# A change to a kernel

A Trainium2 kernel in raw Bass. Each change is traced through the code before it is run; then its result is given, and at the end why.

## The inputs

From the reference program:

~~~python
D_MODEL = 1024
BATCH = 1
SEQ = 1024
DEPTH = 1
N_MIXERS = 3
RMS_EPS = 1e-6
BLOCK = 128
NEG = -1e30
SWA_HEAD_DIM = 64
SWA_HEADS = D_MODEL // SWA_HEAD_DIM
SWA_KV_HEADS = SWA_HEADS // 8
SWA_GROUP = SWA_HEADS // SWA_KV_HEADS
WINDOW = 128
SB_HEAD_DIM = 64
SB_HEADS = D_MODEL // SB_HEAD_DIM
RET_QK_DIM = 256
RET_HEADS = D_MODEL // RET_QK_DIM
RET_V_DIM = 2 * RET_QK_DIM
D_FF = 4 * D_MODEL
N_A = len(range(0, DEPTH, N_MIXERS))
N_B = len(range(1, DEPTH, N_MIXERS))
N_C = len(range(2, DEPTH, N_MIXERS))
GRID_W = 64
CTX_LEN = 256
MLA_HEADS = 8
QK_NOPE = 64
QK_ROPE = 32
QK_DIM = QK_NOPE + QK_ROPE
V_DIM = 64
Q_LORA = 384
KV_LORA = 256
ROPE_THETA = 10000.0
Q_BLOCK = 128
F_GROUPS = 4
F_GROUP_DIM = 128
D_F = F_GROUPS * F_GROUP_DIM
OFF_Q = 0
OFF_KV = OFF_Q + Q_LORA
OFF_KPE = OFF_KV + KV_LORA
OFF_F = OFF_KPE + QK_ROPE
OFF_GA = OFF_F + D_F
OFF_GB = OFF_GA + D_MODEL
N_IN = OFF_GB + D_MODEL
N_EXPERTS = 16
D_EXPERT = 512
CAPACITY_FACTOR = 2
EPS = 1e-6
def setup_inputs(seed=0):
    out = dict(first_inputs(seed))
    for name, value in second_inputs(seed + 1).items():
        if name != "x":
            out[name + "_2"] = value
    return out
def setup_inputs(seed=0):
    import zlib
    import numpy as np
    out = dict(_drawn_inputs(seed))
    spreads = {}
    factors = {'attn_norm': 5.4,
     'mlp_norm': 3.021,
     'final_norm': 2.885,
     'swa_sinks': 2.858,
     'ctx_2': 8.0,
     'c_ctx_2': 8.0,
     'b_mod_2': 4.457,
     'norm1_g_2': 8.0,
     'q_a_norm_g_2': 8.0,
     'kv_a_norm_g_2': 8.0,
     'w_q_up_2': 4.603,
     'q_norm_g_2': 8.0,
     'k_norm_g_2': 8.0,
     'norm2_g_2': 8.0}
    for name, (base, spread) in spreads.items():
        noise = np.random.default_rng([zlib.crc32(name.encode()), seed]).standard_normal(out[name].shape)
        drawn = base * np.exp(spread * noise) if base else spread * noise
        out[name] = __import__('jax').numpy.asarray(drawn.astype(out[name].dtype))
    for name, factor in factors.items():
        out[name] = (out[name] * factor).astype(out[name].dtype)
    return out
~~~

## The kernel

This version passes the check below. Parts that the changes do not touch are left out, as marked.

~~~python
import itertools
from contextlib import ExitStack
import numpy as np
import concourse.bass as bass
from concourse import mybir
F32 = mybir.dt.float32
F32R = mybir.dt.float32r
U32 = mybir.dt.uint32
ALU = mybir.AluOpType
ACT = mybir.ActivationFunctionType
AX = mybir.AxisListType
P = 128
T = 1024
TC = 256
TA = T + TC
EPS = 1e-6
KB = 1024
MLA_SCALE = 96.0 ** -0.5
O_CONST = 0
O_RING = 7 * KB
N_RAW, N_HL = 3, 4
O_HL = O_RING + N_RAW * 4 * KB
O_X = O_HL + N_HL * 8 * KB
O_U = O_X + 32 * KB
O_V = O_U + 64 * KB
# ... lines 26 to 29 left out
    def wait_ge(self, sem, value):
        if self.met.get(id(sem), 0) < value:
            self.met[id(sem)] = value
            self.e.wait_ge(sem, value)
class Steps:
    def __init__(self, sem):
        self.sem, self.value, self.taken = sem, {}, 0
    def plan(self, *steps):
        for s in steps:
            assert s not in self.value, s
            self.value[s] = len(self.value) + 1
# ... lines 41 to 44 left out
    def one(self, *step):
        self.taken += 1
        assert self.value[step] == self.taken, (step, self.value[step], self.taken)
        return self.sem, 1
class Loads:
    def __init__(self, sem):
        self.sem = sem
    def at(self, n):
        return self.sem, 16 * n
class Stage:
    def __init__(self, sem, name, pool=True):
# ... lines 56 to 61 left out
def f(ap):
    return ap.bitcast(F32)
def mm3(e, o, l, r, first, last, skip=False):
    e.matmul(o, l[0], r[0], start=first, stop=False, skip_group_check=skip)
    e.matmul(o, l[0], r[1], start=False, stop=False, skip_group_check=skip)
    return e.matmul(o, l[1], r[0], start=False, stop=last, skip_group_check=skip)
def _program(nc, A, out, ctx):
    def sem(name):
        return ctx.enter_context(nc.semaphore(name))
    base = (nc.sbuf_base + 31) // 32 * 32
    ctx.enter_context(nc.sbuf_tensor("arena", [P, ARENA // 4], F32))
    psum = ctx.enter_context(nc.psum_tensor("psum", [P, 8, 512], F32))
    def at(name, shape, off, dt=F32):
        return nc.alloc_sbuf_tensor_at(name, [P] + list(shape), dt, offset=base + off)
    def pair(name, shape, off_hi, off_lo):
        return at(name + "_hi", shape, off_hi, F32R), at(name + "_lo", shape, off_lo, F32R)
    def bank(b, lo=0, hi=512):
        return psum[:, b, lo:hi]
    def two(b, c0=0, c1=1024):
        return psum[:, b:b + 2, :].rearrange("p b n -> p (b n)")[:, c0:c1]
    def half(i):
        return slice(512 * i, 512 * i + 512)
# ... lines 84 to 90 left out
    small = at("small", [128], O_CONST + 5120)
# ... lines 92 to 98 left out
    EPSV = vec[:, 112:113]
    INV1024, INV384, INV256 = vec[:, 113:114], vec[:, 114:115], vec[:, 115:116]
    INV_EPS, EPSEPS = vec[:, 117:119], vec[:, 119:120]
    GQD, GKD, GQK = vec[:, 124:125], vec[:, 125:126], vec[:, 126:127]
    consts, vec_in = Loads(sem("consts_in")), Loads(sem("vec_in"))
# ... lines 104 to 107 left out
    turn = [0]
    def next_banks(n=1, but=()):
        b = turn[0]
        while b + n > 8 or set(but) & set(range(b, b + n)):
            b = (b + 1) % 8
        turn[0] = (b + n) % 8
        return b
    emptied = {}
    def claim(pe, b, n=1):
        for i in range(b, b + n):
            for mark in emptied.pop(i, ()):
                pe.wait_ge(*mark)
    def hand_over(b, n, *marks):
        for i in range(b, b + n):
            emptied[i] = marks
    class Raw:
# ... lines 124 to 128 left out
        def landed(self):
            return w_in[self.slot].at(self.load)
        def buf(self):
            return w_raw[self.slot][:, 0:self.width]
# ... lines 133 to 139 stand in the diff
    w_raw += [at(f"rawx{i}", [1024], O_X + 4 * i * KB) for i in range(8)]
    w_in = [Loads(sem(f"raw_in{i}")) for i in range(N_RAW + 23)]
# ... lines 142 to 147 left out
    def lo_mark(t):
        return w_lo, t + 1
    def tile(name, i, done, width=1024):
        tiles.append(Tile(name, i, width, done))
        return len(tiles) - 1
# ... lines 153 to 156 left out
    def sum_tile(src, ready, done, place, width=1024):
        t = tile(None, None, done, width)
        tiles[t].src, tiles[t].ready = src, ready
        put(t, place)
        return t
    def place_tiles(t0, t1, ring, few=0):
# ... lines 163 to 170 stand in the diff
        for mark in x.before:
            sp.wait_ge(*mark)
        issued[x.slot] = issued.get(x.slot, 0) + 1
        assert issued[x.slot] == x.load
        sp.e.dma_start(x.buf(), A[x.name][x.i]).then_inc(w_in[x.slot].sem, 16)
# ... lines 176 to 181 left out
        src, (hi, lo) = x.src, w_hl[x.place]
        if not x.side:
            return src, hi[:, 0:x.width], lo[:, 0:x.width]
        both = hi[:, 0:2 * x.width].rearrange("p (k s c) -> p k s c", s=2, c=x.side)
        return src.rearrange("p (k c) -> p k c", c=x.side), both[:, :, 0, :], both[:, :, 1, :]
    def make_hi(act, upto):
        while made["hi"] <= min(upto, len(tiles) - 1 - whole):
            x = tiles[made["hi"]]
            for mark in x.ready:
                act.wait_ge(*mark)
            if x.place_before is not None:
                act.wait_ge(*tiles[x.place_before].done)
            for mark in resume_at.get(made["hi"], ()):
                act.wait_ge(*mark)
            src, hi, _ = parts_of(x)
            act.e.activation(hi, src, ACT.Copy).then_inc(w_hi, 1)
            made["hi"] += 1
    def make_lo(dve, upto):
        while made["lo"] <= min(upto, len(tiles) - 1 - whole):
            x = tiles[made["lo"]]
            dve.wait_ge(w_hi, made["lo"] + 1)
            src, hi, lo = parts_of(x)
            dve.e.tensor_tensor(lo, src, f(hi), ALU.subtract).then_inc(w_lo, 1)
            made["lo"] += 1
    def use(pe, t):
        pe.wait_ge(w_lo, t + 1)
        return w_hl[tiles[t].place]
    def cols(w, k, n):
        return w[0][:, k * n:(k + 1) * n], w[1][:, k * n:(k + 1) * n]
    def ch(t, k, c0=0, c1=1024):
        return t[0][:, k, c0:c1], t[1][:, k, c0:c1]
    class Norm:
        def __init__(self, name, sg, n, sq, inv, width=T, slot=0, but=(), scale=None, col=0):
# ... lines 215 to 220 left out
        def plan_banks(self, but=()):
            self.b = next_banks(self.banks, but)
        def buf(self, k):
            return self.sq[1 + k % (len(self.sq) - 1) if k else 0][:, 0:self.w]
        def square(self, act, k, x, *marks):
# ... lines 226 to 230 left out
            scale = 1.0 if self.scale is None else self.scale[:, k:k + 1]
# ... lines 232 to 247 left out
        def root(self, act, *marks):
# ... lines 249 to 251 left out
            act.e.activation(st[:, self.slot, self.col], psum[:, self.b_sum, 0:self.nb], ACT.Sqrt,
                             bias=EPSV).then_inc(*self.s.act.one(self.name, "sd"))
# ... lines 254 to 280 left out
    class NormH(Norm):
# ... lines 282 to 296 left out
        def square_half(self, act, i, x, *marks):
# ... lines 298 to 302 left out
            scale = 1.0 if self.scale is None else self.scale[:, k:k + 1]
# ... lines 304 to 364 left out
    U = pair("U", [8, 1024], O_U, O_U + 32 * KB)
# ... lines 366 to 373 left out
    zeros = at("zeros", [512], O_V + 16 * KB, F32R)
# ... lines 375 to 399 left out
        for dst, src in ((ident, "ident"), (ones, "ones"), (gq, "gq"), (gk, "gk"), (rope, "rope")):
# ... lines 401 to 455 left out
        for _ in range(24):
# ... lines 457 to 492 left out
    B_T, B_O = (0, 1), (kv_b[2], kv_b[3])
# ... lines 494 to 584 left out
        tiles[T_Q[j]].done = sw.pe("q", j, 1)
# ... lines 586 to 601 left out
        src = bank(B_T[i]).rearrange("p (n h d) -> p n h d", n=4, h=2)
# ... lines 603 to 608 left out
            pool.e.dma_start(bS[z][:], A["bias"][z]).then_inc(bias_in[z].sem, 16)
# ... lines 610 to 618 left out
                pool.e.dma_start(bS[(j + 3) % 2][:], A["bias"][j + 3]).then_inc(bias_in[(j + 3) % 2].sem, 16)
# ... lines 620 to 960 left out
    turn[0] = 2
# ... lines 962 to 968 left out
        tiles[T_SO[n]].done = so.pe(n, 1)
# ... lines 970 to 1131 left out
        T_S.append(sum_tile(S_X[s].buf(), (S_X[s].landed() if y is None else ml.dve("S", s),), step_done(s),
                            S_PLACES[s % 4]))
# ... lines 1134 to 1550 left out
        dve.e.tensor_tensor(x.buf(), x.buf(), y.buf(), op).then_inc(*ml.dve.one("S", s))
# ... lines 1552 to 1631 left out
                e.tensor_tensor(buf(h, 0), buf(h, 0), buf(h, j), ALU.add).then_inc(*ml.dve.one(name, "add", h, j))
# ... lines 1633 to 1696 left out
    x1_out = [Loads(sem(f"x1_out{i}")) for i in range(4)]
    r1_out = Loads(sem("r1_out"))
    fn = Stage(sem, "final_norm", pool=False)
    g_b = [2, 4, 6, 0]
# ... lines 1701 to 1734 left out
    def project(pe, gs, i, ks=range(8)):
# ... lines 1736 to 1807 left out
    def final_dve(dve):
# ... lines 1809 to 1819 left out
            u_lo(dve, n - 1)
        u_lo(dve, 15)
# ... lines 1822 to 1851 stand in the diff
                pool.wait_ge(*x2_mark(k, h))
            pool.e.dma_start(A["x1s"][:, k, :], X[:, k, :]).then_inc(x1_out[k // 2].sem, 16)
        pool.wait_ge(*fn.pe("sums", 0))
# ... lines 1855 to 1871 stand in the diff
            if g:
                act.wait_ge(*fo.dve("fo", g - 1))
            act.e.activation(f2nd[:], bank(g_b[g] + 1), ACT.Copy).then_inc(*fo.act.one("second", g))
        def hi(g):
            act.wait_ge(*fo.dve("fold", g))
            if g > 1:
                act.wait_ge(*fo.pe("chan", g - 2))
            act.e.activation(FF[g % 2][0][:], ff[g % 2][:], ACT.Copy).then_inc(*fo.act.one("hi", g))
            for s in range(2):
                if g:
# ... lines 1882 to 1937 stand in the diff
            x, a, b = ff[g % 2], bank(g_b[g]), f2nd
            dve.wait_ge(*fo.act("second", g))
            if g > 1:
                dve.wait_ge(*fo.act("alt", g - 2, 1))
# ... lines 1942 to 1944 left out
            if g:
                dve.wait_ge(*fo.dve("fold", g - 1))
            e.tensor_tensor(fe[:, 1:512], a[:, 1:512], b[:, 511:0:-1], ALU.add).then_inc(*fo.dve.one("fe", g))
            e.tensor_tensor(fo_[:, 1:512], a[:, 1:512], b[:, 511:0:-1], ALU.subtract).then_inc(*fo.dve.one("fo", g))
# ... lines 1949 to 1957 left out
        def lo(g):
            dve.wait_ge(*fo.act("hi", g))
            e.tensor_tensor(FF[g % 2][1][:], ff[g % 2][:], f(FF[g % 2][0][:]), ALU.subtract).then_inc(
# ... lines 1961 to 1993 stand in the diff
        lo(1)
        make_lo(dve, T_DFT[1])
        z_lo(0)
        fold(2)
# ... lines 1998 to 2052 stand in the diff
    csq = [at(f"csq{i}", [256], O_V + (32 + i) * KB) for i in range(2)]
    ctmp = [at(f"ctmp{i}", [256], O_V + (34 + i) * KB) for i in range(2)]
    cdg = at("cdg", [2, P], O_V + 36 * KB)
    gbs = [at(f"gb{i}", [1024], O_V + (40 + 4 * i) * KB) for i in range(2)]
    tsb = [at(f"tsb{i}", [1024], O_V + (48 + 4 * i) * KB) for i in range(2)]
    ctx_in = Loads(sem("ctx_in"))
    ts_out = [Loads(sem(f"ts_out{i}")) for i in range(2)]
    gb = Stage(sem, "gate_b", pool=False)
    gmraw = [at(f"gmraw{i}", [512], O_V + (16 + 2 * i) * KB) for i in range(4)]
# ... lines 2062 to 2070 stand in the diff
            gb.act.plan(*[("nc", "sq", k) for k in range(8)])
            gb.dve.plan(*[("nc", "add", k) for k in range(1, 8)])
# ... lines 2073 to 2087 stand in the diff
        if j == 4:
            for k in range(8):
                gb.dve.plan(("ct", k))
                gb.act.plan(("ch", k))
                gb.dve.plan(("cl", k))
# ... lines 2093 to 2109 stand in the diff
    def gate_mods_in(pool, j):
        for i in range(4):
            if j:
                pool.wait_ge(*gb.dve("mod", 60 + 4 * j + i))
            pool.e.dma_start(gmraw[i][:], A["w_mod"][64 + 4 * j + i]).then_inc(gmraw_in[i].sem, 16)
# ... lines 2115 to 2130 left out
    def gates_b_act(act):
        for j in range(8):
            if j == 1:
                act.wait_ge(*gsrow_in.at(1))
                act.e.activation(gsrow[:], gsrow[:], ACT.Silu).then_inc(*gb.act.one("silu"))
                for k in range(8):
                    nc_.square(act, k, cT[:, k, :], ctx_in.at(1))
            make_hi(act, T_GB[j] + 3)
# ... lines 2139 to 2147 stand in the diff
            if j == 4:
                for k in range(8):
# ... lines 2150 to 2168 stand in the diff
                dve.wait_ge(*gb.pe("nc", "row"))
                for k in range(8):
# ... lines 2171 to 2174 left out
                    dve.wait_ge(*gb.act("ch", k))
                    dve.e.scalar_tensor_tensor(HCl[k // 4][:, k % 4, :], ctmp[k % 2][:], CSH1[:, k:k + 1], f(HC[:, k, :]),
                                               ALU.add, ALU.subtract).then_inc(*gb.dve.one("cl", k))
            if j:
# ... lines 2179 to 2184 stand in the diff
                nc_.sums(pe)
# ... lines 2186 to 2208 stand in the diff
    ks = [at(f"ks{i}", [TA], O_X + (8 + 5 * i) * KB) for i in range(2)]
    ss, kss, qeps, rk, rk2 = (small[:, a:b] for a, b in ((0, 80), (80, 90), (90, 98), (98, 108), (108, 118)))
# ... lines 2211 to 2213 left out
    ga_out = [Loads(sem(f"ga_out{i}")) for i in range(2)]
# ... lines 2215 to 2243 left out
    tiles[T_KPE].side = 32
# ... lines 2245 to 2324 left out
    def turn_rotary_keys(pe):
        claim(pe, kt_b, 2)
        for n in range(10):
            if n % 4 == 0:
                pe.wait_ge(*la.act("kp", n // 4))
            m = pe.e.transpose(two(kt_b)[:, 64 * n:64 * n + 64], kpT[0:64, n * P:n * P + P], ident[0:64, 0:64])
# ... lines 2331 to 2337 stand in the diff
                act.wait_ge(*la.pe("q", k, i))
                if (k, i) == (2, 0):
                    for s in range(2):
                        act.wait_ge(*ts_out[s].at(4))
                act.e.activation(cq[k][0][:, half(i)], bank(la_b["q", k, i]), ACT.Copy, scale=GQA[:, k:k + 1]).then_inc(
# ... lines 2343 to 2348 left out
        for k in range(2):
            make_hi(act, T_KVA[k] + 3)
            for i, (c0, c1) in enumerate(K_COLS):
                b = bank(la_b["k", k, i], 0, c1 - c0)
                act.wait_ge(*la.pe("k", k, i))
                act.e.activation(ck[0][:, k, c0:c1], b, ACT.Copy, scale=GKVA[:, k:k + 1]).then_inc(
# ... lines 2355 to 2357 left out
        for i, (c0, c1) in enumerate(K_COLS):
            act.wait_ge(*la.pe("kp", i))
            act.e.activation(kpT[0:64, c0:c1], psum[0:64, kp_b[i], 0:c1 - c0], ACT.Copy).then_inc(
                *la.act.one("kp", i))
    def latent_dve(dve):
# ... lines 2363 to 2383 left out
        dve.e.tensor_scalar(qeps, psum[:, sum_b, 0:8], EPS, 96 * EPS, ALU.add, ALU.mult).then_inc(*la.dve.one("qeps"))
        dve.e.tensor_copy(rk, psum[:, sum_b, 8:18]).then_inc(*la.dve.one("msk"))
        dve.wait_ge(*la.pe("kpt"))
        dve.e.tensor_reduce(kpe[:], two(kt_b)[:, 0:640].rearrange("p (n h e) -> p n e h", n=10, h=2), AX.X, ALU.add).then_inc(
# ... lines 2388 to 2497 left out
        act.e.activation(rk, rk, ACT.Sqrt, bias=EPSV).then_inc(*hd.act.one("rootk"))
# ... lines 2499 to 2531 left out
        act.e.activation(d, s, ACT.Copy, scale=rk[:, n:n + 1]).then_inc(*hd.act.one("v", n))
# ... lines 2533 to 2596 left out
        (d, s), hi = v_copy(n, 1), v_copy(n, 0)[0]
# ... lines 2598 to 2609 left out
        pool.e.tensor_tensor(D, D, cos, ALU.mult).then_inc(*hd.pool.one(*step("cos")))
# ... lines 2611 to 2648 left out
    S = psum[:, 0:5, :].rearrange("p b n -> p (b n)")
# ... lines 2650 to 2775 left out
        D, nb, _ = heads_of(who)
# ... lines 2777 to 2859 left out
        scale = 1.0
# ... lines 2861 to 2980 left out
                dve.e.tensor_tensor(lo[:], bank(t_bank("turn", n)), f(hi[:]), ALU.subtract).then_inc(
                    *at_s.dve.one("turn", n))
# ... lines 2983 to 3020 left out
    turn[0] = 2
# ... lines 3022 to 3032 left out
        T_AO.append(tile("w_ao", j, mg.pe("ao", j, 1), 512))
# ... lines 3034 to 3096 left out
            pool.e.dma_start(tsl[j % 3][:], A["ts"][j]).then_inc(ts_in[j % 3].sem, 16)
# ... lines 3098 to 3212 left out
        hi, lo = XS[n % 2]
# ... lines 3214 to 3222 left out
            e.tensor_tensor(mask, ident[:, 0:8], ident[:, 32:40], ALU.add).then_inc(*rt.dve.one("two"))
# ... lines 3224 to 3227 left out
            e.tensor_tensor(SDC[:], ident[:, 0:72], ident[:, 0:72], ALU.subtract).then_inc(*rt.dve.one("zero"))
# ... lines 3229 to 3355 left out
        scale = r4[:, r:r + 1] if r < 8 else 1.0
# ... lines 3357 to 3461 left out
        for _ in range(n):
# ... lines 3463 to 3548 left out
            steps(("turn" if steps == moe.pe.plan else "xe", 0, h))
# ... lines 3550 to 3711 left out
        def scale(e_, c0=0, c1=1024):
# ... lines 3713 to 3837 left out
    with nc.Block() as block:
        @block.sync
        def _(e):
# ... lines 3841 to 3850 left out
        def _(e):
# ... lines 3852 to 3856 left out
        def _(e):
# ... lines 3858 to 3862 left out
        def _(e):
# ... lines 3864 to 3868 left out
        def _(e):
# ... lines 3870 to 3875 left out
def constants():
# ... lines 3877 to 3890 left out
    r = np.concatenate([np.cos(ang), np.sin(ang) * sgn], -1).astype(np.float32)
    c["rope"] = np.ascontiguousarray(r.reshape(8, 128, 64).transpose(1, 0, 2))
# ... lines 3893 to 3899 stand in the diff
    so[0] = 1 - 2 * (np.arange(256) % 2)
    c["dft_t"] = np.ascontiguousarray(np.stack([np.concatenate([y[0:128], y[128:256], z[0:128], z[128:256]], 1)
# ... lines 3902 to 3904 left out
def lay_out(x, attn_norm, mlp_norm, final_norm, swa_w_qkv, swa_sinks, swa_w_o, mlp_w_up, mlp_w_down,
# ... lines 3906 to 3909 left out
    def cols(w, n):
        k, m = w.shape
        return np.ascontiguousarray(
            w.reshape(k // 128, 128, m // n, n).transpose(2, 1, 0, 3).reshape(m // n, 128, k // 128 * n))
# ... lines 3914 to 3946 left out
    r["w_ga"], r["w_gb"] = cols(w[:, 1184:2208], 128), cols(w[:, 2208:3232], 128)
    r["w_qup"] = cols(w_q_up_2[0], 256)
# ... lines 3949 to 3955 stand in the diff
    u = w_e_up_2[0].reshape(16, 4, 2, 128, 512).transpose(0, 1, 3, 2, 4).reshape(16, 4, 128, 1024)
    d = w_e_down_2[0].reshape(16, 4, 128, 1024)
# ... lines 3958 to 3961 left out
def kernel(**inputs):
# ... lines 3963 to 3965 left out
    arrays, A = {}, {}
    for name, a in lay_out(**{k: np.asarray(v) for k, v in inputs.items()}).items():
        arrays[f"in_{name}"] = a
        A[name] = nc.dram_tensor(f"in_{name}", a.shape, F32, kind="ExternalInput").ap()
    for name, shape in SCRATCH.items():
        A[name] = nc.dram_tensor(name, shape, F32, kind="Internal").ap()
# ... lines 3972 to 3975 left out
~~~

## The check

Each version is built for the chip and then run in the instruction-level simulator with its race detector on. The run must end, and the outputs must be finite and agree with the reference within bounds. A version can fail by a data race, a semaphore race, a deadlock, NaN or inf, wrong values, a read of memory that it has not written, or a refusal by the build. The simulator fills memory that was never written with NaN and refuses most reads of bytes that still belong to an earlier tile.

## Change 1, to the kernel above

~~~diff
--- before.py
+++ after.py
@@ -133,7 +133,7 @@
     class Tile:
         def __init__(self, name, i, width, done):
             self.name, self.i, self.width, self.done, self.side = name, i, width, done, 0
-            self.raw, self.src, self.ready = None, None, ()
+            self.raw, self.src, self.ready, self.folded = None, None, (), None
     tiles = []
     w_raw = [at(f"raw{i}", [1024], O_RING + i * 4 * KB) for i in range(N_RAW)]
     w_raw += [at(f"rawe{i}", [1024], O_V + 4 * i * KB) for i in range(15)]
@@ -163,8 +163,12 @@
         for t in range(t0, t1):
             x = tiles[t]
             x.raw = Raw(x.name, x.i, x.width, ring[(t - t0) % len(ring)])
-            x.raw.freed.append(lo_mark(t))
-            x.src, x.ready = x.raw.buf(), (x.raw.landed(),)
+            if x.folded:
+                x.raw.freed.append(x.folded[1])
+                x.src, x.ready = x.folded[0], (x.folded[1],)
+            else:
+                x.raw.freed.append(lo_mark(t))
+                x.src, x.ready = x.raw.buf(), (x.raw.landed(),)
             put(t, few if t == few else t % few if few else (t - T_Q[7] - 1) % N_HL)
     issued = {}
     def load_raw(sp, x):
@@ -1822,30 +1826,33 @@
         dve.wait_ge(*fn.act("sd1", 0))
         dve.e.reciprocal(r1, s1).then_inc(*fn.dve.one("r1"))
     ff = [at(f"ff{i}", [1024], O_V + 4 * i * KB) for i in range(2)]
-    Yr = ff
     FF = [pair(f"FF{i}", [1024], O_V + (16 + 8 * i) * KB, O_V + (20 + 8 * i) * KB) for i in range(2)]
     Z = [pair(f"Z{i}", [1024], o, o + 4 * KB) for i, o in enumerate((O_V + 32 * KB, O_V + 48 * KB))]
-    cd = pair("cd", [256], O_V + 40 * KB, O_V + 41 * KB)
-    cdr = at("cdr", [256], O_V + 42 * KB)
+    Z64 = pair("Z64", [4, 96], O_V + 8 * KB, O_V + 10 * KB)
+    w64r = at("w64r", [1024], O_V + 12 * KB)
+    cd = pair("cd", [130], O_V + 40 * KB, O_V + 40 * KB + 544)
+    cdr = at("cdr", [422], O_V + 40 * KB + 1088)
+    C_E, C_64 = 130, 322
     fe = at("fe", [512], O_V + 43 * KB)
     fo_ = at("fo", [512], O_V + 45 * KB)
     alt = [at(f"alt{i}", [P], O_V + 47 * KB + 512 * i) for i in range(2)]
-    f2nd, p2nd = at("f2nd", [512], O_V + 56 * KB), at("p2nd", [512], O_V + 58 * KB)
-    gx, ex, y512 = small[:, 96:108], small[:, 108:120], small[:, 120:124]
-    Y = pair("Y", [4, 1024], O_X, O_X + 16 * KB)
-    cd_in = Loads(sem("cd_in"))
+    f2nd = at("f2nd", [512], O_V + 56 * KB)
+    gx, ex, nE, y512 = small[:, 96:108], small[:, 108:117], small[:, 117:120], small[:, 120:123]
+    FA = pair("FA", [2, 512], O_X, O_X + 4 * KB)
+    FB = pair("FB", [2, 512], O_X + 8 * KB, O_X + 12 * KB)
+    M64 = at("M64", [512], O_X + 16 * KB, F32R)
+    W64 = at("W64", [1024], O_X + 18 * KB, F32R)
+    B_E, B_E64, B_64 = g_b[1] + 1, g_b[3] + 1, g_b[3]
+    cd_in, w64_in = Loads(sem("cd_in")), Loads(sem("w64_in"))
     fo = Stage(sem, "fourier", pool=False)
     fo.act.plan(("cd",))
-    fo.dve.plan(("cd",), ("zero", 0), ("zero", 1))
-    fo.pe.plan(("f", 0), ("f", 1), ("f", 2), ("e", 0), ("chan", 0), ("e", 1), ("chan", 1), ("f", 3), ("pos", 0), ("e", 2),
-               ("chan", 2), ("pos", 1), ("e", 3), ("chan", 3), ("pos", 2), ("pos", 3))
-    turn[0] = g_b[0]
+    fo.dve.plan(("cd",), ("zero", 0), ("zero", 1), ("z64",))
+    fo.pe.plan(("f", 0), ("f", 1), ("f", 2), ("chan", 0), ("chan", 1), ("f", 3), ("e", 0), ("pos", 0), ("chan", 2),
+               ("chan", 3), ("e", 1), ("e", 2), ("pos", 1), ("pos", 2))
     T_F = [tile("w_f", g, fo.pe("f", g)) for g in range(4)]
-    T_DFT = [tile("dft_t", c, fo.pe("pos", 3)) for c in range(2)]
+    T_DFT = [tile("dft_t", c, fo.pe("pos", 2)) for c in range(2)]
     def f_mark(g):
         return fo.pe("f", g)
-    def y_mark(g):
-        return fo.dve("ylo", g)
     def four_pool(pool):
         for k in (4, 5, 6, 7, 0, 1, 2, 3):
             for h in range(2):
@@ -1855,17 +1862,30 @@
         pool.e.dma_start(cdr[:], A["dft_c"]).then_inc(cd_in.sem, 16)
         pool.wait_ge(*fn.dve("r1"))
         pool.e.dma_start(A["r1s"].rearrange("a (b p) -> p (a b)", p=P), r1, allow_slow_non_contiguous=True).then_inc(r1_out.sem, 16)
-    for what, g in (("second", 0), ("second", 1), ("hi", 0), ("hi", 1), ("second", 2), ("e", 0), ("z", 0), ("e", 1),
-                    ("hi", 2), ("z", 1), ("second", 3), ("p2", 0), ("e", 2), ("hi", 3), ("z", 2), ("yhi", 0),
-                    ("p2", 1), ("e", 3), ("z", 3), ("yhi", 1), ("p2", 2), ("yhi", 2), ("p2", 3), ("yhi", 3)):
+        pool.e.dma_start(w64r[0:96], A["w_f64"]).then_inc(w64_in.sem, 16)
+    for what, g in (("second", 0), ("second", 1), ("hi", 0), ("hi", 1), ("second", 2), ("z", 0), ("z", 1), ("hi", 2),
+                    ("second", 3), ("e", 0), ("hi", 3), ("z", 2), ("z", 3), ("w64", 0), ("a", 0), ("b", 0), ("e", 1),
+                    ("e", 2), ("a", 1), ("b", 1), ("a", 2)):
         fo.act.plan((what, g), *([("alt", g, 0), ("alt", g, 1)] if what == "hi" else []))
     for what, g in (("fold", 0), ("fold", 1), ("lo", 0), ("lo", 1), ("z", 0), ("fold", 2), ("z", 1), ("lo", 2),
-                    ("fold", 3), ("lo", 3), ("y", 0), ("z", 2), ("ylo", 0), ("y", 1), ("z", 3), ("ylo", 1), ("y", 2),
-                    ("ylo", 2), ("y", 3), ("ylo", 3)):
+                    ("fold", 3), ("lo", 3), ("z", 2), ("z", 3), ("a", 0), ("b", 0), ("w64", 0), ("a", 1), ("b", 1),
+                    ("a", 2)):
         if what == "fold":
             fo.dve.plan(("fe", g), ("fo", g), ("fold", g))
         else:
             fo.dve.plan((what, g))
+    def z_views(g, x):
+        z = Z[g // 2][x][:].rearrange("p (b n h c) -> p b n h c", b=2, n=4, h=2)[:, :, :, g % 2, :]
+        b = psum[:, g_b[g]:g_b[g] + 2, 0:264].rearrange("p b (n c) -> p b n c", c=66)
+        return z, b[:, :, :, 0:64]
+    def z64_views(g, x):
+        z = Z64[x][:].rearrange("p n (r c) -> p n r c", r=3)[:, :, :, g]
+        b = psum[:, g_b[g], 0:264].rearrange("p (n c) -> p n c", c=66)[:, :, 64:65]
+        return z, b.to_broadcast([P, 4, 3])
+    def cos_rows(i):
+        if i < 2:
+            return slice(0, P), bank(g_b[2 * i]), FA[0][:, i, :]
+        return slice(0, 96), bank(B_64), M64[:]
     def four_act(act):
         def second(g):
             act.wait_ge(*f_mark(g))
@@ -1882,56 +1902,74 @@
                     act.wait_ge(*fo.act("alt", g - 1, s))
                 act.e.activation(alt[s][:], ff[g % 2][:, s:256:2], ACT.Copy, scale=(1.0, -1.0)[s],
                                  accum_out=gx[:, 3 * g + 1 + s:3 * g + 2 + s]).then_inc(*fo.act.one("alt", g, s))
-        def one(g):
-            act.wait_ge(*fo.pe("e", g))
-            act.e.activation(ex[:, 3 * g:3 * g + 3], psum[:, g_b[g] + 1, 0:3], ACT.Copy,
-                             accum_out=y512[:, g:g + 1]).then_inc(*fo.act.one("e", g))
+        def edge(i):
+            act.wait_ge(*fo.pe("e", i))
+            b, c, r = (B_E, 0, P) if i == 0 else (B_E64, 0, P) if i == 1 else (B_E64, 4, 96)
+            act.e.activation(nE[0:r, i:i + 1], psum[0:r, b, c:c + 1], ACT.Copy, scale=-1.0)
+            act.e.activation(ex[0:r, 3 * i:3 * i + 3], psum[0:r, b, c:c + 3], ACT.Copy,
+                             accum_out=y512[0:r, i:i + 1]).then_inc(*fo.act.one("e", i))
         def z(g):
             act.wait_ge(*fo.pe("chan", g))
-            if g > 1:
-                act.wait_ge(*fo.pe("pos", g - 2))
-            act.e.activation(Z[g % 2][0][:], two(g_b[g]), ACT.Copy).then_inc(*fo.act.one("z", g))
-        def second_p(g):
-            act.wait_ge(*fo.pe("pos", g))
-            if g:
-                act.wait_ge(*fo.dve("y", g - 1))
-            act.e.activation(p2nd[:], bank(g_b[g] + 1), ACT.Copy).then_inc(*fo.act.one("p2", g))
-        def y_hi(g):
-            act.wait_ge(*fo.dve("y", g))
             if g == 0:
-                for i in range(4):
-                    act.wait_ge(*x1_out[i].at(2))
-            act.e.activation(Y[0][:, g, :], Yr[g % 2][:], ACT.Copy).then_inc(*fo.act.one("yhi", g))
+                act.wait_ge(*fo.dve("z64"))
+            d, src = z64_views(g, 0)
+            act.e.activation(d, src, ACT.Copy)
+            d, src = z_views(g, 0)
+            act.e.activation(d, src, ACT.Copy).then_inc(*fo.act.one("z", g))
+        def cosines(i):
+            act.wait_ge(*fo.pe("pos", i))
+            act.wait_ge(*fo.act("e", i))
+            r, a, d = cos_rows(i)
+            if i == 0:
+                for k in range(4):
+                    act.wait_ge(*x1_out[k].at(2))
+            act.e.activation(d[r, 0:256:2], a[r, 0:256:2], ACT.Identity, bias=ex[r, 3 * i:3 * i + 1])
+            act.e.activation(d[r, 1:256:2], a[r, 1:256:2], ACT.Identity, bias=nE[r, i:i + 1])
+            act.e.activation(d[r, 256:512], a[r, 256:512], ACT.Copy).then_inc(*fo.act.one("a", i))
+        def sines(i):
+            act.e.activation(FB[0][:, i, :], bank(g_b[2 * i] + 1), ACT.Copy).then_inc(*fo.act.one("b", i))
         act.wait_ge(*cd_in.at(1))
-        act.e.activation(cd[0][:], cdr[:], ACT.Copy).then_inc(*fo.act.one("cd"))
+        act.e.activation(cd[0][:], cdr[:, 0:130], ACT.Copy).then_inc(*fo.act.one("cd"))
         make_hi(act, T_F[3])
         second(0)
         second(1)
         hi(0)
         hi(1)
         second(2)
-        one(0)
         make_hi(act, T_DFT[1])
         z(0)
-        one(1)
+        z(1)
         hi(2)
-        z(1)
-        make_hi(act, T_DFT[1] + 1)
+        make_hi(act, T_GB[0])
         second(3)
-        second_p(0)
-        one(2)
+        edge(0)
         hi(3)
         z(2)
-        y_hi(0)
-        second_p(1)
-        one(3)
         z(3)
-        y_hi(1)
-        second_p(2)
-        make_hi(act, T_DFT[1] + 2)
-        y_hi(2)
-        second_p(3)
-        y_hi(3)
+        act.wait_ge(*w64_in.at(1))
+        for k in range(4):
+            act.wait_ge(*x1_out[k].at(2))
+        act.e.activation(W64[0:96, :], w64r[0:96, :], ACT.Copy).then_inc(*fo.act.one("w64", 0))
+        cosines(0)
+        sines(0)
+        make_hi(act, T_FO[0])
+        edge(1)
+        edge(2)
+        cosines(1)
+        sines(1)
+        cosines(2)
+    def fold_weights(dve, j):
+        x, w = tiles[T_FO[j]].raw, wsum[j % 2]
+        dve.wait_ge(*x.landed())
+        if j > 1:
+            dve.wait_ge(*gb.pe("fo", j - 2))
+            dve.wait_ge(*lo_mark(T_FO[j - 2]))
+        else:
+            for k in range(4):
+                dve.wait_ge(*x1_out[k].at(2))
+        dve.e.tensor_tensor(w[:, 0:256], x.buf()[:, 0:256], x.buf()[:, 256:512], ALU.add)
+        dve.e.tensor_tensor(w[:, 256:512], x.buf()[:, 256:512], x.buf()[:, 0:256], ALU.subtract).then_inc(
+            *gb.dve.one("wsum", j))
     def four_dve(dve):
         e = dve.e
         def fold(g):
@@ -1961,33 +1999,31 @@
                 *fo.dve.one("lo", g))
         def z_lo(g):
             dve.wait_ge(*fo.act("z", g))
-            e.tensor_tensor(Z[g % 2][1][:], two(g_b[g]), f(Z[g % 2][0][:]), ALU.subtract).then_inc(
-                *fo.dve.one("z", g))
-        def y(g):
-            a, b, x, E = bank(g_b[g]), p2nd, Yr[g % 2], ex[:, 3 * g:3 * g + 1]
-            dve.wait_ge(*fo.act("alt", 2 + g % 2, 1))
-            dve.wait_ge(*fo.dve("lo", 2 + g % 2))
-            if g > 1:
-                dve.wait_ge(*fo.dve("ylo", g - 2))
-            dve.wait_ge(*fo.act("e", g))
-            dve.wait_ge(*fo.act("p2", g))
-            e.tensor_copy(x[:, 512:513], y512[:, g:g + 1])
-            e.scalar_tensor_tensor(x[:, 0:512:4], a[:, 0:256:2], E, b[:, 0:256:2], ALU.add, ALU.subtract)
-            e.scalar_tensor_tensor(x[:, 1020:515:-4], a[:, 2:256:2], E, b[:, 2:256:2], ALU.add, ALU.add)
-            e.scalar_tensor_tensor(x[:, 2:512:4], a[:, 1:256:2], E, b[:, 1:256:2], ALU.subtract, ALU.subtract)
-            e.scalar_tensor_tensor(x[:, 1022:513:-4], a[:, 1:256:2], E, b[:, 1:256:2], ALU.subtract, ALU.add)
-            e.tensor_tensor(x[:, 1:512:2], a[:, 256:512], b[:, 256:512], ALU.subtract)
-            e.tensor_tensor(x[:, 1023:512:-2], a[:, 256:512], b[:, 256:512], ALU.add).then_inc(*fo.dve.one("y", g))
-        def y_lo(g):
-            dve.wait_ge(*fo.act("yhi", g))
-            e.tensor_tensor(Y[1][:, g, :], Yr[g % 2][:], f(Y[0][:, g, :]), ALU.subtract).then_inc(
-                *fo.dve.one("ylo", g))
+            d, src = z64_views(g, 1)
+            e.tensor_tensor(d, src, f(z64_views(g, 0)[0]), ALU.subtract)
+            d, src = z_views(g, 1)
+            e.tensor_tensor(d, src, f(z_views(g, 0)[0]), ALU.subtract).then_inc(*fo.dve.one("z", g))
+        def cosines_lo(i):
+            dve.wait_ge(*fo.act("a", i))
+            _, a, d = cos_rows(i)
+            r, o = (slice(0, P), FA[1][:, i, :]) if i < 2 else (slice(64, 96), d)
+            E = ex[r, 3 * i:3 * i + 1]
+            e.scalar_tensor_tensor(o[r, 0:256:2], a[r, 0:256:2], E, f(d[r, 0:256:2]), ALU.add, ALU.subtract)
+            e.scalar_tensor_tensor(o[r, 1:256:2], a[r, 1:256:2], E, f(d[r, 1:256:2]), ALU.subtract, ALU.subtract)
+            e.tensor_tensor(o[r, 256:512], a[r, 256:512], f(d[r, 256:512]), ALU.subtract).then_inc(
+                *fo.dve.one("a", i))
+        def sines_lo(i):
+            dve.wait_ge(*fo.act("b", i))
+            e.tensor_tensor(FB[1][:, i, :], bank(g_b[2 * i] + 1), f(FB[0][:, i, :]), ALU.subtract).then_inc(
+                *fo.dve.one("b", i))
         make_lo(dve, T_F[3])
         dve.wait_ge(*fo.act("cd"))
-        e.tensor_tensor(cd[1][:], cdr[:], f(cd[0][:]), ALU.subtract).then_inc(*fo.dve.one("cd"))
+        e.tensor_tensor(cd[1][:], cdr[:, 0:130], f(cd[0][:]), ALU.subtract).then_inc(*fo.dve.one("cd"))
         dve.wait_ge(*fn.dve("lo", 7, 0))
         for i in range(2):
             e.memset(ff[i][:, 512:513], 0.0).then_inc(*fo.dve.one("zero", i))
+        e.memset(f(Z64[0][:]), 0.0)
+        e.memset(f(Z64[1][:]), 0.0).then_inc(*fo.dve.one("z64"))
         fold(0)
         fold(1)
         lo(0)
@@ -1998,55 +2034,79 @@
         z_lo(1)
         lo(2)
         fold(3)
+        make_lo(dve, T_GB[0])
         lo(3)
-        y(0)
         z_lo(2)
-        y_lo(0)
-        make_lo(dve, T_DFT[1] + 1)
-        y(1)
         z_lo(3)
-        y_lo(1)
-        make_lo(dve, T_DFT[1] + 2)
-        y(2)
-        y_lo(2)
-        y(3)
-        y_lo(3)
+        cosines_lo(0)
+        sines_lo(0)
+        fold_weights(dve, 0)
+        dve.wait_ge(*fo.act("w64", 0))
+        e.tensor_tensor(W64[32:64, :], w64r[32:64, :], f(W64[32:64, :]), ALU.subtract).then_inc(
+            *fo.dve.one("w64", 0))
+        make_lo(dve, T_FO[0])
+        cosines_lo(1)
+        sines_lo(1)
+        cosines_lo(2)
+        fold_weights(dve, 1)
     def four_pe(pe):
         def over_channels(g):
             x = FF[g % 2]
             pe.wait_ge(*fo.dve("fold", g))
-            pe.wait_ge(*fo.act("alt", g, 1))
-            pe.e.matmul(psum[:, g_b[g] + 1, 0:3], cdr[:, 0:128], gx[:, 3 * g:3 * g + 3], start=True,
-                        stop=True).then_inc(*fo.pe.one("e", g))
             pe.wait_ge(*fo.dve("cd"))
             pe.wait_ge(*fo.dve("lo", g))
             for n in range(8):
-                b, c, o = g_b[g] + n // 4, 128 * (n // 4), 128 * (n % 4)
-                if n == 4:
-                    pe.wait_ge(*fo.act("e", g))
-                m = mm3(pe.e, bank(b, o, o + 128), [y[:, n * P:n * P + P] for y in x], [y[:, c:c + 128] for y in cd],
+                b, c, w, o = g_b[g] + n // 4, 66 * (n // 4), 66 - 2 * (n // 4), 66 * (n % 4)
+                m = mm3(pe.e, bank(b, o, o + w), [y[:, n * P:n * P + P] for y in x], [y[:, c:c + w] for y in cd],
                         True, True)
             m.then_inc(*fo.pe.one("chan", g))
-        def over_positions(g):
+        def edge(i):
+            b, c, r = (B_E, 0, P) if i == 0 else (B_E64, 0, P) if i == 1 else (B_E64, 4, 96)
+            gs = (2 * i, 2 * i + 1) if i < 2 else range(4)
+            for g in gs:
+                pe.wait_ge(*fo.act("alt", g, 1))
+                o = C_E + 64 * (g % 2) if i < 2 else C_64 + 3 - g
+                m = pe.e.matmul(psum[0:r, b, c:c + 3], cdr[:, o:o + r], gx[:, 3 * g:3 * g + 3], start=g == gs[0],
+                                stop=g == gs[-1])
+            m.then_inc(*fo.pe.one("e", i))
+        def over_positions(i):
             ws = [use(pe, t) for t in T_DFT]
-            pe.wait_ge(*fo.dve("z", g))
+            pe.wait_ge(*fo.dve("z", 2 * i + 1))
             for n in range(8):
-                b, c, o = g_b[g] + n // 4, 256 * (n % 4), 256 * (n % 4 // 2)
-                m = mm3(pe.e, bank(b, o, o + 256), [y[:, n * P:n * P + P] for y in Z[g % 2]],
+                b, c, o = g_b[2 * i] + n // 4, 256 * (n % 4), 256 * (n % 4 // 2)
+                m = mm3(pe.e, bank(b, o, o + 256), [y[:, n * P:n * P + P] for y in Z[i]],
                         [y[:, c:c + 256] for y in ws[n // 4]], n % 2 == 0, n % 2 == 1)
-            m.then_inc(*fo.pe.one("pos", g))
-            hand_over(g_b[g], 2, fo.dve("y", g))
+            m.then_inc(*fo.pe.one("pos", i))
+            hand_over(g_b[2 * i], 1, fo.dve("a", i))
+            hand_over(g_b[2 * i] + 1, 1, fo.dve("b", i))
+        def middle_rows():
+            w = use(pe, T_DFT[0])
+            for n in range(4):
+                o = 256 * (n // 2)
+                m = mm3(pe.e, psum[0:96, B_64, o:o + 256], [y[:, n, :] for y in Z64],
+                        [y[:, 256 * n:256 * n + 256] for y in w], n % 2 == 0, n % 2 == 1)
+            m.then_inc(*fo.pe.one("pos", 2))
+            hand_over(B_64, 1, fo.dve("a", 2))
         for g in range(3):
             project(pe, (g,), 0).then_inc(*fo.pe.one("f", g))
         over_channels(0)
         over_channels(1)
         project(pe, (3,), 0).then_inc(*fo.pe.one("f", 3))
+        pe.wait_ge(*fo.dve("z", 1))
+        edge(0)
         over_positions(0)
+        hand_over(B_E, 1, fo.act("e", 0))
+        hand_over(g_b[1], 1, fo.dve("z", 1))
         over_channels(2)
+        over_channels(3)
+        gate_b(pe, 0, 0)
+        pe.wait_ge(*fo.dve("z", 3))
+        edge(1)
+        edge(2)
+        hand_over(B_E64, 1, fo.act("e", 2))
         over_positions(1)
-        over_channels(3)
-        over_positions(2)
-        over_positions(3)
+        middle_rows()
+        gate_b(pe, 0, 1)
     cT = at("cT", [8, 256], O_V + 8 * KB)
     HC = at("HC_hi", [8, 256], O_V, F32R)
     HCl = [at(f"HC_lo{i}", [4, 256], O_V + (28 + 28 * i) * KB, F32R) for i in range(2)]
@@ -2062,9 +2122,15 @@
     gsrow = at("gsrow", [1024], O_V + 24 * KB)
     gmraw_in = [Loads(sem(f"gmraw_in{i}")) for i in range(4)]
     gsrow_in = Loads(sem("gsrow_in"))
+    wsum = [at(f"wsum{i}", [512], O_X + (22 + 2 * i) * KB) for i in range(2)]
+    sines = [at(f"sines{i}", [512], O_X + (26 + 2 * i) * KB) for i in range(2)]
     gb_b, fo_b = {}, {}
     T_GB, T_FO = [], []
-    nc_ = Norm("nc", gb, 8, csq, INV1024, width=TC)
+    B_512 = B_E
+    turn[0] = B_64
+    nc_ = Norm("nc", gb, 8, csq, INV1024, width=TC, but=(B_512,))
+    turn[0] = g_b[2]
+    gb.dve.plan(("wsum", 0), ("wsum", 1))
     for j in range(8):
         if j == 1:
             gb.act.plan(("silu",))
@@ -2073,15 +2139,17 @@
         if j == 2:
             gb.pe.plan(("nc", "sum"))
         if j == 4:
-            nc_.plan_banks()
+            nc_.plan_banks((B_512,))
             gb.pe.plan(("nc", "row"))
         for i in range(2):
-            gb_b[j, i] = next_banks()
+            gb_b[j, i] = next_banks(1, (B_512,)) if j else (g_b[1], g_b[0])[i]
         for i in range(2):
-            fo_b[j, i] = next_banks()
-        gb.pe.plan(("gb", j, 0), ("gb", j, 1), ("fo", j, 0), ("fo", j, 1))
-        gb.act.plan(("gb", j, 0), ("gb", j, 1))
-        gb.dve.plan(("fo", j, 0), ("fo", j, 1))
+            fo_b[j, i] = next_banks(1, (B_512,)) if j else (g_b[0] + 1, B_E64)[i]
+        gb.pe.plan(("gb", j, 0), ("gb", j, 1), ("sines", j), ("fo", j))
+        gb.act.plan(("gb", j, 0), ("gb", j, 1), ("sines", j))
+        gb.dve.plan(("fo", j), ("ts", j))
+        if j < 6:
+            gb.dve.plan(("wsum", j + 2))
         if j == 2:
             gb.act.plan(("nc", "sd"))
             gb.dve.plan(("nc", "rs"), ("nc", "dg"))
@@ -2093,17 +2161,19 @@
         if j:
             gb.dve.plan(*[("mod", 60 + 4 * j + i) for i in range(4)])
         T_GB.append(tile("w_gb", j, gb.pe("gb", j, 1)))
-        T_FO.append(tile("w_fo", j, gb.pe("fo", j, 1), 512))
+        T_FO.append(tile("w_fo", j, gb.pe("fo", j), 512))
+        tiles[T_FO[j]].folded = wsum[j % 2][:], gb.dve("wsum", j)
     gb.dve.plan(*[("mod", 92 + i) for i in range(4)], *[("late", i) for i in range(3)])
     def hc(k):
         return HC[:, k, :], HCl[k // 4][:, k % 4, :]
     def gates_b_pool(pool):
+        pool.wait_ge(*fo.pe("pos", 2))
+        pool.wait_ge(*fo.dve("w64", 0))
         pool.e.dma_start(cT[:], A["ctxT"]).then_inc(ctx_in.sem, 16)
-        pool.wait_ge(*fo.pe("chan", 3))
         pool.e.dma_start(gsrow[:], A["c_b"]).then_inc(gsrow_in.sem, 16)
         gate_mods_in(pool, 0)
         for j in range(8):
-            pool.wait_ge(*gb.dve("fo", j, 1))
+            pool.wait_ge(*gb.dve("ts", j))
             pool.e.dma_start(A["ts"][j], tsb[j % 2][:]).then_inc(ts_out[j % 2].sem, 16)
             if j:
                 gate_mods_in(pool, j)
@@ -2139,9 +2209,13 @@
             for i in range(2):
                 act.wait_ge(*gb.pe("gb", j, i))
                 if j > 1:
-                    act.wait_ge(*gb.dve("fo", j - 2, i))
+                    act.wait_ge(*gb.dve("ts", j - 2))
                 act.e.activation(gbs[j % 2][:, half(i)], bank(gb_b[j, i]), ACT.Sigmoid).then_inc(
                     *gb.act.one("gb", j, i))
+            act.wait_ge(*gb.pe("sines", j))
+            if j > 1:
+                act.wait_ge(*gb.dve("fo", j - 2))
+            act.e.activation(sines[j % 2][:], bank(fo_b[j, 1]), ACT.Copy).then_inc(*gb.act.one("sines", j))
             if j == 2:
                 nc_.root(act)
             make_hi(act, T_FO[j] + 3)
@@ -2150,19 +2224,29 @@
                     act.wait_ge(*gb.dve("ct", k))
                     act.e.activation(HC[:, k, :], ctmp[k % 2][:], ACT.Identity,
                                      bias=CSH1[:, k:k + 1]).then_inc(*gb.act.one("ch", k))
+    def merge_four(dve, j):
+        t, a, b = tsb[j % 2], bank(fo_b[j, 0]), sines[j % 2]
+        dve.wait_ge(*gb.pe("fo", j))
+        dve.wait_ge(*gb.act("sines", j))
+        if j > 1:
+            dve.wait_ge(*ts_out[j % 2].at(j // 2))
+        dve.e.tensor_tensor(t[:, 0:512].rearrange("p (q s) -> p s q", s=2), a.rearrange("p (s q) -> p s q", s=2),
+                            b[:].rearrange("p (s q) -> p s q", s=2), ALU.add)
+        dve.e.tensor_tensor(t[:, 1022:513:-2], a[:, 1:256], b[:, 1:256], ALU.subtract)
+        dve.e.tensor_tensor(t[:, 1023:512:-2], a[:, 256:512], b[:, 256:512], ALU.subtract)
+        dve.e.tensor_copy(t[:, 512:513], psum[:, B_512, j:j + 1]).then_inc(*gb.dve.one("fo", j))
+        dve.wait_ge(*gb.dve("fo", j))
+        dve.wait_ge(*gb.act("gb", j, 1))
+        dve.e.tensor_tensor(t[:], t[:], gbs[j % 2][:], ALU.mult).then_inc(*gb.dve.one("ts", j))
     def gates_b_dve(dve):
         for j in range(8):
             if j == 1:
                 for k in range(1, 8):
                     nc_.add(dve, k)
             make_lo(dve, T_FO[j] + 3)
-            for i in range(2):
-                dve.wait_ge(*gb.pe("fo", j, i))
-                dve.wait_ge(*gb.act("gb", j, i))
-                if j > 1:
-                    dve.wait_ge(*ts_out[j % 2].at(j // 2))
-                dve.e.tensor_tensor(tsb[j % 2][:, half(i)], bank(fo_b[j, i]), gbs[j % 2][:, half(i)],
-                                    ALU.mult).then_inc(*gb.dve.one("fo", j, i))
+            merge_four(dve, j)
+            if j < 6:
+                fold_weights(dve, j + 2)
             if j == 2:
                 nc_.diag(dve, cdg)
             if j == 4:
@@ -2179,6 +2263,36 @@
                 gate_mods(dve, j - 1)
         gate_mods(dve, 7)
         late_modulation(dve)
+    def gate_b(pe, j, i):
+        w, b = use(pe, T_GB[j]), gb_b[j, i]
+        claim(pe, b)
+        for k in range(8):
+            m = mm3(pe.e, bank(b), cols(w, k, 128), ch(U, k, 512 * i, 512 * i + 512), k == 0, k == 7)
+        m.then_inc(*gb.pe.one("gb", j, i))
+        hand_over(b, 1, gb.act("gb", j, i))
+    def fourier_out(pe, j):
+        w, (a, b) = use(pe, T_FO[j]), (fo_b[j, 0], fo_b[j, 1])
+        claim(pe, b)
+        pe.wait_ge(*fo.dve("b", 1))
+        for i in range(2):
+            m = mm3(pe.e, bank(b), cols(w, 2 + i, 128), ch(FB, i, 0, 512), i == 0, i == 1)
+        m.then_inc(*gb.pe.one("sines", j))
+        hand_over(b, 1, gb.act("sines", j))
+        claim(pe, a)
+        pe.wait_ge(*fo.dve("a", 1))
+        for i in range(2):
+            mm3(pe.e, bank(a), cols(w, i, 128), ch(FA, i, 0, 512), i == 0, False)
+        pe.wait_ge(*fo.dve("w64", 0))
+        pe.wait_ge(*fo.dve("a", 2))
+        pe.e.matmul(bank(a), W64[0:96, j * P:j * P + P], M64[0:96, :], start=False, stop=True)
+        if j == 0:
+            claim(pe, B_512)
+        to = psum[:, B_512, j:j + 1]
+        for i in range(2):
+            pe.e.matmul(to, wsum[j % 2][:, i * P:i * P + P], y512[:, i:i + 1], start=i == 0, stop=False)
+        pe.e.matmul(to, f(W64[0:64, j * P:j * P + P]), y512[0:64, 2:3], start=False, stop=True).then_inc(
+            *gb.pe.one("fo", j))
+        hand_over(a, 1, gb.dve("fo", j))
     def gates_b_pe(pe):
         for j in range(8):
             if j == 2:
@@ -2186,23 +2300,11 @@
             if j == 4:
                 nc_.rows(pe, cdg)
                 hand_over(nc_.b, 1, gb.dve("ct", 7))
-            w = use(pe, T_GB[j])
-            for i in range(2):
-                b = gb_b[j, i]
-                claim(pe, b)
-                for k in range(8):
-                    m = mm3(pe.e, bank(b), cols(w, k, 128), ch(U, k, 512 * i, 512 * i + 512), k == 0, k == 7)
-                m.then_inc(*gb.pe.one("gb", j, i))
-                hand_over(b, 1, gb.act("gb", j, i))
-            w = use(pe, T_FO[j])
-            for i in range(2):
-                b = fo_b[j, i]
-                claim(pe, b)
-                for g in range(4):
-                    pe.wait_ge(*y_mark(g))
-                    m = mm3(pe.e, bank(b), cols(w, g, 128), ch(Y, g, 512 * i, 512 * i + 512), g == 0, g == 3)
-                m.then_inc(*gb.pe.one("fo", j, i))
-                hand_over(b, 1, gb.dve("fo", j, i))
+            if j:
+                for i in range(2):
+                    gate_b(pe, j, i)
+            fourier_out(pe, j)
+        hand_over(B_512, 1, gb.dve("fo", 7))
     cq = [pair(f"cq{k}", [1024], O_V + (32 + 8 * k) * KB, O_V + (36 + 8 * k) * KB) for k in range(3)]
     ck = pair("ck", [2, TA], O_V + 8 * KB, O_V + 18 * KB)
     qs = [at(f"qs{i}", [1024], O_X + 4 * i * KB) for i in range(2)]
@@ -2331,7 +2433,7 @@
         m.then_inc(*la.pe.one("kpt"))
         hand_over(kt_b, 2, la.dve("kpe"))
     def latent_act(act):
-        act.wait_ge(*gb.dve("fo", 7, 1))
+        act.wait_ge(*gb.dve("ts", 7))
         for k in range(3):
             make_hi(act, T_QA[k] + 3)
             for i in range(2):
@@ -3893,7 +3995,12 @@
     n = np.arange(128)
     a = 2 * np.pi * (np.outer(n, n) % 128) / 128
     s = 1.0 / np.sqrt(1024.0 * 128.0)
-    c["dft_c"] = np.concatenate([np.cos(a) * s, np.sin(a) * s], -1).astype(np.float32)
+    d = np.zeros((128, 422), np.float64)
+    d[:, 0:65], d[:, 66:130] = np.cos(a[:, 0:65]) * s, np.sin(a[:, 0:64]) * s
+    d[:, 130:194] = d[:, 258:322] = d[:, 0:64]
+    for o in (325, 357, 389):
+        d[:, o] = d[:, 64]
+    c["dft_c"] = d.astype(np.float32)
     n, m = np.arange(256)[:, None], np.arange(256)[None, :]
     even, odd = (2 * np.pi * (n * t % 1024) / 1024 for t in (2 * m, 2 * m + 1))
     so = np.sin(odd)
@@ -3949,7 +4056,14 @@
     w = w_kv_up_2[0].reshape(256, 8, 128)
     r["w_kup"] = cols(w[:, :, :64].reshape(256, 512), 512)
     r["w_vup"] = cols(w[:, :, 64:].reshape(256, 512), 512)
-    r["w_ao"], r["w_fo"] = cols(w_o_attn_2[0], 128), cols(w_fourier_2[0], 128)
+    r["w_ao"] = cols(w_o_attn_2[0], 128)
+    w = w_fourier_2[0].reshape(4, 128, 1024)
+    mirrored = np.zeros((4, 64, 1024), np.float32)
+    mirrored[:, 1:] = w[:, :64:-1]
+    r["w_fo"] = cols(np.concatenate([w[:, 0:64].reshape(256, 1024), mirrored.reshape(256, 1024)]), 128)
+    r["w_f64"] = np.zeros((96, 1024), np.float32)
+    for o in (0, 32, 64):
+        r["w_f64"][o:o + 4] = w[:, 64]
     r["w_out"] = cols(w_out_2[0], 128)
     r["w_r"] = np.ascontiguousarray(w_router_2[0].reshape(8, 128, 16).transpose(1, 0, 2))
     g = w_e_gate_2[0].reshape(16, 4, 2, 128, 512).transpose(0, 1, 3, 2, 4).reshape(16, 4, 128, 1024)
~~~

### Trace

1. Inventory in diff order.
 - `Tile.folded` and `place_tiles`: w_fo tiles take their source from `wsum`; the raw slot is freed by the wsum mark.
 - Buffers: Z64, w64r, smaller cd, `cdr` [422], FA/FB/M64/W64 in O_X; `small` columns are recut and Y removed.
 - The `fo` plans are rewritten, and w_f64 is loaded by DMA.
 - `four_act`, `four_dve` and `four_pe` use half channels (64), a channel-64 path, edges in banks 5 and 1, and gate 0 hoisted.
 - `wsum`, `sines`, B_512 = bank 5; bank maps for j=0; `gb` plans; Pool waits.
 - `merge_four`, `gate_b`, `fourier_out`; host constants and weights.

2. Space. cd hi is 520 B in a 544 B step, and cdr starts at 40K+1088 and takes 1688 B, ending at 40K+2776, below `fe` at 43K. Z64 parts are 1536 B at 8K and 10K; w64r fills 12K to 16K. In O_X: FA 0-8K, FB 8-16K, M64 16-18K, W64 18-22K, wsum 22-26K, sines 26-30K, inside the old 32K. In `small`, gx 96-107, ex 108-116, nE 117-119, y512 120-122 are disjoint.

3. Do plans match the issued order? PE gives f0 f1 f2 chan0 chan1 f3 e0 pos0 chan2 chan3 e1 e2 pos1 pos2, as planned. ACT from z0: z0 z1 hi2 second3 e0 hi3 z2 z3 w64 a0 b0 e1 e2 a1 b1 a2, equal. DVE ends fold3 lo3 z2 z3 a0 b0 w64 a1 b1 a2, equal. In `gb.dve`, wsum 0 and 1 come first, then per j: fo, ts, wsum j+2, matching `merge_four` then `fold_weights`. `gb.act` sines follows the two gb steps. Counts agree.

4. Channel algebra. cdr columns 0:65 are cosines and 66:130 sines; matmuls take w=66 and 64, and `z_views` reads 0:64 of each 66 slot. The unwritten tail of the sine slots is not read. Z is laid (b n h c), so each 128-column lhsT holds two groups, matching w_fo rows g*64+c. Mirrored weights `w[:, :64:-1]` are 63 rows for channels 1..63. The sum A(Wc+Wm)+B(Wm-Wc) equals the two `wsum` halves. Channel 0 has mirrored weight 0 and sine 0.

5. Edge windows. For i=0, g=0 starts at 130 and g=1 at 194; the cosine blocks sit at 130:194 and 258:322, giving rows 0-63 and 64-127. For i=2, o=325-g; columns 325, 357, 389 land on rows g, 32+g, 64+g; the largest end is 421, within 422. All 96 rows are written, the others with zero.

6. M64 and W64. M64 rows are hi, hi, lo; W64 rows hi, lo, hi. Their product is hi·hi + lo·hi + hi·lo. The column at 512 uses `f(W64[0:64])` with y512 rows 0:64, summing hi and lo. Starts at partitions 32 and 64 with 32 rows are the same for the SBUF inputs, and each DVE instruction has at most one PSUM tensor.

7. Position merge. a[s*256+q] goes to 2q+s; `1022:513:-2` has 255 items against a[:,1:256]; `1023:512:-2` has 256; 512 is separate. Every column is covered. E is added at even q and subtracted at odd q, as the removed code did. The multiply waits on `gb.dve("fo", j)`, closing the same-engine read after write.

8. Overlays. Does cT (8-16K) overwrite Z64 or w64r early? Pool waits `fo.pe("pos", 2)` and `fo.dve("w64", 0)`; ACT read w64r before that. gsrow and gmraw lie on FF, whose last reader chan 3 precedes pos 2. gbs[0] lies on cdr, read by edge 2 after gate 0; ACT passes `edge(2)` before any Sigmoid. tsb lies on Z[1]; DVE waits for fo 0, later than pos 1. O_X writers wait on `x1_out[k].at(2)` on ACT and in `fold_weights`.

9. Z64 zeroing. ACT waits `fo.dve("z64")` at g=0; the DVE lo follows ACT z. These memsets come after r1 in the DVE stream, and before the change the cT load also began after r1. Earlier owners of those bytes stand in omitted lines.

10. Weight flow as a deadlock question. Let GB0=a, FO0=a+1, and so on. At j=0 ACT makes up to a+3, needing wsum 1, the last line of `four_dve`. At j=1 it needs wsum 2, issued after merge 0, which needs fo 0, sines 0 and gb 0. At a middle j, FO(j+1) needs wsum j+1, after merge j-1. The last is wsum 7 after merge 5. With ring 3, FO2's slot waits for GB1 lo, made before merge 0. Reuse of wsum waits for `gb.pe("fo", j - 2)` and `lo_mark`. No cycle appears.

11. Hoisting. FO0 hi waits for f3 and wsum 0; DVE issues wsum 0 before its `make_lo(T_FO[0])`. GB1 reuses the place of DFT0, done at pos 2, and is requested only in `gates_b_act`. ACT `edge(0)` waits for e0, whose PE gate is z 1; DVE reaches z 1 without e0. This closes too.

12. Banks. edge(0) writes bank 5 after z 1. Gate 0 uses 4 (z 1) and 2 (a 0); the outputs use 3 (b 0) and 1 (act e 2). Later picks skip 5, which is claimed once with act e 0 and returned after fo 7.

13. Can PE write a bank while another engine reads it? In bank 1, PE `edge(2)` writes columns 4:7 directly after `edge(1)`, while ACT may read columns 0:3, having waited only for e1. In bank 5, PE writes column 1 without waiting for merge 0 reading column 0. The bytes are disjoint, and a `start=True` clears bits, not data, so values survive. The Trainium skill's PSUM page states that an engine pair on one bank and quadrant at the same time collides even at disjoint columns.

14. Would those accesses meet in time? Before ACT reaches `edge(1)` it issues w64, cosines 0, sines 0 and a weight split waiting on DVE, whereas the PE edges are seven tiny matmuls after z 3. For bank 5, between fo 0 and column 1 PE runs gate 1: 48 matmuls of 512 columns, about 10 µs, plus sines, while merge 0 takes a few µs. Overlap is improbable, but no semaphore forbids it; the result hinges on whether the detector judges banks by order or by actual overlap.

15. Weighing. Arithmetic, counts, overlays and waits close. The riskiest access is the B_512 column write beside the merge read: its bytes are disjoint and only the timing separates the bank use. The forecast is a pass, with a bank conflict as the main alternative.

Verdict before the run: it passes the check (chance of passing: 62 in 100).

### Result

The version failed with a data race.

~~~text
PsumBankConflict: PSUM bank conflict (core 0): Activation READ(psum) and the earlier PE WRITE(psum) both use PSUM bank 1, partitions 0-31, and nothing orders them: the earlier instruction is PE instruction #4958 and engine Activation is only synchronized with PE instructions through #4954.
Prior Instruction I-15563 :  PE Matmult out=[dt.float32@psum_set+516:[[4096, 96], [1, 3]]] in=[dt.float32@small_56_set+105:[[128, 128], [1, 3]], dt.float32@cdr_200_set+322:[[422, 128], [1, 96]]] start_tensor_calc=False stop_tensor_calc=True tile_size=(128, 128) tile_position=(0, 0)  update:S[fourier_products]++1
Current Instruction I-3703 : ACT Activation wait:S[fourier_products]>=11 out=[dt.float32@small_56_set+118:[[128, 128], [1, 1]]] in=[dt.float32@psum_set+512:[[4096, 128], [1, 1]], 0, -1, 0] func=ActivationFunctionType.Copy 
~~~

## Trying a fix

Step 13 found it: PE #4958, the last matmul of `edge(2)`, writes bank 1 columns 4:7, while ACT's `nE` copy reads column 0 after `fourier_products` 11, e1, synchronized through #4954. The read needs e2, and bank 5's `B_512` columns need a claim for every j.

~~~diff
--- before.py
+++ after.py
@@ -1904,5 +1904,5 @@
                                  accum_out=gx[:, 3 * g + 1 + s:3 * g + 2 + s]).then_inc(*fo.act.one("alt", g, s))
         def edge(i):
-            act.wait_ge(*fo.pe("e", i))
+            act.wait_ge(*fo.pe("e", 2 if i else 0))
             b, c, r = (B_E, 0, P) if i == 0 else (B_E64, 0, P) if i == 1 else (B_E64, 4, 96)
             act.e.activation(nE[0:r, i:i + 1], psum[0:r, b, c:c + 1], ACT.Copy, scale=-1.0)
@@ -2286,6 +2286,5 @@
         pe.wait_ge(*fo.dve("a", 2))
         pe.e.matmul(bank(a), W64[0:96, j * P:j * P + P], M64[0:96, :], start=False, stop=True)
-        if j == 0:
-            claim(pe, B_512)
+        claim(pe, B_512)
         to = psum[:, B_512, j:j + 1]
         for i in range(2):
@@ -2294,4 +2293,5 @@
             *gb.pe.one("fo", j))
         hand_over(a, 1, gb.dve("fo", j))
+        hand_over(B_512, 1, gb.dve("fo", j))
     def gates_b_pe(pe):
         for j in range(8):
@@ -2305,5 +2305,4 @@
                     gate_b(pe, j, i)
             fourier_out(pe, j)
-        hand_over(B_512, 1, gb.dve("fo", 7))
     cq = [pair(f"cq{k}", [1024], O_V + (32 + 8 * k) * KB, O_V + (36 + 8 * k) * KB) for k in range(3)]
     ck = pair("ck", [2, TA], O_V + 8 * KB, O_V + 18 * KB)
~~~

ACT now reads bank 1 only after both edge products, and PE's next write there claims act e2. Column j+1 of bank 5 waits for merge j. PE reaches e2 with alt 3 and z 3, both issued earlier, and merge j needs only PE fo j, so neither wait closes a cycle. No count changes. The remaining risk is a later fault, in left-out lines or in values, that the first stop hid. Chance of passing: 77 in 100.

The patched version passed the check.

The run confirms that the reported conflict is gone and that no other fault stops the check; the patched version was not run on a chip. The patch cures the fault by real order. It gives up ACT's `edge(1)` overlapping PE's `edge(2)`, and PE's column write overlapping the previous merge. The bank 5 hunks were not tested alone. For bank 1, a PE wait for `fo.act("e", 1)` before `edge(2)` would also give the order; it was not run. The forecast says that merge j "needs only PE fo j"; it also waits for `sines` j, `gb` j and, from j = 2, `ts_out`.

## Why change 1 failed

The deciding rule comes from the message and from the Trainium skill's PSUM page: two engines may not use one bank and 32-partition quadrant at the same time, even at disjoint columns. Before the change each group's edge result had its own bank, `g_b[g] + 1`, and PE waited for `fo.act("e", g)` before it wrote that bank again.

On a chip, the skill page says a real overlap raises `PSUM_COLLISION` and mostly returns wrong data to a colliding reader. Whether these accesses overlap in time is not run; ACT likely arrives late.

The trace in hindsight. Step 13 named the failing pair. Step 14 then dismissed it with "Overlap is improbable, but no semaphore forbids it", as though estimated timing could close an ordering question, and it left open whether the detector judges by order. The message judges by order: "nothing orders them". Step 15's "waits close" contradicts step 13, and it called the bank 5 column write the riskiest access, while the reported pair is in bank 1.

Step 14 also miscounted "seven tiny matmuls": `edge(1)` has two and `edge(2)` four, so six.

The bank 5 column write beside the merge's `tensor_copy` is also unordered by the printed lines of the failing version: the claims before column 1 carry no `fo` 0 mark, and the splits of the weights for j=1 come before merge 0. The patched version orders it, because `fourier_out` claims `B_512` for every j and hands it over with the mark `gb.dve("fo", j)`. Its failure alone is not run.

To carry over. When a change packs several small results into one PSUM bank at different columns, check that semaphores order every two accesses to one quadrant of that bank by different engines, two reads included, and look also at writes issued after the one that a read waits for. Neither disjoint columns nor an estimate of timing supplies that order.
